# A change to a kernel

A Trainium2 kernel in raw Bass. Each change is traced through the code before it is run; then its result is given, and at the end why.

## The inputs

From the reference program:

~~~python
D_MODEL = 1024
BATCH = 1
SEQ = 512
DEPTH = 2
GRID_W = 64
CTX_LEN = 256
HEAD_DIM = 64
A_HEADS = 8
A_KV_HEADS = 2
A_GROUP = A_HEADS // A_KV_HEADS
A_BLOCK = 128
ROPE_THETA = 10000.0
B_HEADS = 8
NA_ROWS = 8
NA_COLS = 16
C_GROUPS = 4
C_GROUP_W = 128
BRANCH_W = 512
N_BRANCH = 3
D_FF = -(-8 * D_MODEL // (3 * 256)) * 256
IN_SIZES = (A_HEADS * HEAD_DIM, A_KV_HEADS * HEAD_DIM, A_KV_HEADS * HEAD_DIM,
            B_HEADS * HEAD_DIM, B_HEADS * HEAD_DIM, B_HEADS * HEAD_DIM,
            C_GROUPS * C_GROUP_W, N_BRANCH * D_MODEL)
IN_SPLITS = tuple(sum(IN_SIZES[:i + 1]) for i in range(len(IN_SIZES) - 1))
D_IN = sum(IN_SIZES)
DEEPNORM_ALPHA = (2.0 * DEPTH) ** 0.25
DEEPNORM_BETA = (8.0 * DEPTH) ** -0.25
LN_EPS = 1e-6
RMS_EPS = 1e-6
kernel_name = 'hybrid_gqa_natten_fnet_dit_block'
_drawn_inputs = setup_inputs
def setup_inputs(seed: int = 0) -> dict:
    key = jax.random.key(seed)
    ks = jax.random.split(key, 18)
    def nrm(k, shape, s):
        return jax.random.normal(k, shape, jnp.float32) * s
    D = D_MODEL
    return {
        'x': nrm(ks[0], (BATCH, SEQ, D), 1.0),
        'c': nrm(ks[1], (BATCH, D), 1.0),
        'ctx': nrm(ks[2], (BATCH, CTX_LEN, D), 1.0),
        'c_ctx': nrm(ks[3], (D,), 1.0),
        'w_ada': nrm(ks[4], (DEPTH, D, 6 * D), 0.5 * D ** -0.5),
        'b_ada': nrm(ks[5], (DEPTH, 6 * D), 0.02),
        'w_in': nrm(ks[6], (DEPTH, D, D_IN), D ** -0.5),
        'q_norm': 1.0 + nrm(ks[7], (DEPTH, HEAD_DIM), 0.02),
        'k_norm': 1.0 + nrm(ks[8], (DEPTH, HEAD_DIM), 0.02),
        'rpb': nrm(ks[9], (DEPTH, B_HEADS, 2 * NA_ROWS - 1, 2 * NA_COLS - 1), 0.2),
        'w_branch': nrm(ks[10], (DEPTH, N_BRANCH, BRANCH_W, D), BRANCH_W ** -0.5),
        'w_out': nrm(ks[11], (DEPTH, D, D), D ** -0.5 * DEEPNORM_BETA),
        'ln1_g': 1.0 + nrm(ks[12], (DEPTH, D), 0.02),
        'ln1_b': nrm(ks[13], (DEPTH, D), 0.02),
        'w_gu': nrm(ks[14], (DEPTH, D, 2 * D_FF), D ** -0.5),
        'w_down': nrm(ks[15], (DEPTH, D_FF, D), D_FF ** -0.5 * DEEPNORM_BETA),
        'ln2_g': 1.0 + nrm(ks[16], (DEPTH, D), 0.02),
        'ln2_b': nrm(ks[17], (DEPTH, D), 0.02),
    }
def setup_inputs(seed=0):
    import zlib
    import numpy as np
    out = dict(_drawn_inputs(seed))
    spreads = {}
    factors = {'ctx': 7.433,
     'c_ctx': 3.058,
     'b_ada': 5.739,
     'q_norm': 27.648,
     'k_norm': 26.454,
     'rpb': 24.152}
    for name, (base, spread) in spreads.items():
        noise = np.random.default_rng([zlib.crc32(name.encode()), seed]).standard_normal(out[name].shape)
        drawn = base * np.exp(spread * noise) if base else spread * noise
        out[name] = __import__('jax').numpy.asarray(drawn.astype(out[name].dtype))
    for name, factor in factors.items():
        out[name] = (out[name] * factor).astype(out[name].dtype)
    return out
~~~

## The kernel

This version passes the check below. Parts that the changes do not touch are left out, as marked.

~~~python
import concourse.bass as bass
from concourse import mybir
import math
import numpy as np
F32 = mybir.dt.float32
F32R = mybir.dt.float32r
I32 = mybir.dt.int32
ALU = mybir.AluOpType
ACT = mybir.ActivationFunctionType
AX = mybir.AxisListType
DEPTH = 2
D = 1024
LAT, CTX = 512, 256
P = 128
KD = D // P
LT, CT = LAT // P, CTX // P
ALLT = LT + CT
TOK = LAT + CTX
# ... lines 19 to 23 left out
BRANCH = 512
KB = BRANCH // P
# ... lines 26 to 29 left out
PARTS = ((0, 8), (8, 6), (14, 8))
# ... lines 31 to 43 left out
FILLS = 8
KEY_COPIES = 2 * 16
FILL_STEPS = 3 * KD
BIAS_HALF = BIAS_W // 2
SCORES_AT = ((0, 1024), (0, 768))
# ... lines 49 to 55 stand in the diff
ADA_WINDOWS = {"tokens_a": (16, 32), "merge_c": (32, 48)}
ADA_LOADS = {"tokens_a": {2: 3, 3: 3, 4: 3, 5: 3, 6: 3, 7: 1}, "merge_c": {3: 3, 7: 2, 8: 3, 9: 2, 10: 3, 11: 3}}
ADA_AFTER_PAIR = (4, 6, 6, 0)
ADA_BESIDE = {("gate_up", 0): (48, 4), ("down", 0): (60, 4), ("gate_up", 1): (72, 3), ("down", 1): (81, 4),
              ("gate_up", 2): (93, 1)}
# ... lines 61 to 66 left out
FIRST_EVACS = KB + KB // 2
# ... lines 68 to 76 left out
class Phase:
    def __init__(self, kind, layer, tiles, unit, units, part=None):
        self.kind, self.layer, self.tiles, self.unit, self.units, self.part = kind, layer, tiles, unit, units, part
        self.width = tiles * P
        self.first, self.chunks = 0, 0
        self.groups = ()
        self.at = {}
def plan():
    phases, unit = [], 0
    def add(kind, layer, tiles, units=0, part=None):
        nonlocal unit
        phases.append(Phase(kind, layer, tiles, unit, units, part))
        unit += units
    def add_bridge(layer, part, units):
        add("bridge", layer, LT if layer else ALLT, units, part=part)
        phases[-1].groups = GROUPS[layer, part]
    def add_part(name, layer, part, lead=0):
        first, chunks = PARTS[part]
        add(name, layer, LT if layer else ALLT, 2 * (chunks - lead) if name == "gate_up" else KD, part=part)
# ... lines 96 to 101 left out
    for layer in range(DEPTH):
        t = ALLT if layer < DEPTH - 1 else LT
# ... lines 104 to 117 left out
        add_bridge(layer, 1, 2 * KD + (KB if layer < DEPTH - 1 else 0))
    counts = {}
    for ph in phases:
        ph.at = dict(counts)
# ... lines 122 to 146 left out
        last, n = ends(ph), len(ph.groups)
# ... lines 148 to 188 left out
def build(nc, x_in, ctx_in, cond, cond_cols, w_first, w_ada, b_ada, stream, qk_gain, norm_rows, bias, ident_in,
# ... lines 190 to 201 left out
    K = 1024
# ... lines 203 to 205 left out
    h_hi = sb("h_hi", [P, KD, TOK], F32R)
    H_LO = cursor[0]
    h_lo = sb("h_lo", [P, KD, TOK], F32R)
# ... lines 209 to 231 left out
    R = cursor[0]
# ... lines 233 to 247 left out
    o_sb = sb("o_sb", [P, KB, 2, TOK], F32R, at=R)
    gates_a = sb("gates_a", [P, KD, TOK], at=R + 33 * K)
    v_b = sb("v_b", [P, KB, ALLT, 2, 2 * HD], F32R, at=R + 6 * K)
    gate_b = sb("gate_b", [P, 4, TOK], at=R + 72 * K)
# ... lines 252 to 286 left out
    ps = nc.alloc_psum_tensor("ps", [P, 8, 512], F32)
    def span(bank, width, start=0):
# ... lines 289 to 293 left out
    def product(bank, width, rows=slice(0, P)):
        return ps[rows, bank:bank + 2, 0:HALF] if width > LAT else ps[rows, bank, 0:width]
    def halves(cols, width):
        return cols.rearrange("p (a b) -> p a b", b=HALF) if width > LAT else cols
# ... lines 298 to 305 left out
    FIRST_TURNS = ((0, LAT, ps[:, 6, :]), (LAT, TOK, ps[:, 7, 0:CTX]))
# ... lines 307 to 311 left out
    def S(name):
        if name not in sems:
            sems[name] = nc.alloc_semaphore(name)
        return sems[name]
# ... lines 316 to 321 left out
    def after(ph, n=1):
        return phases[phases.index(ph) + n]
    PRIMED = ("gated", "branch_read", "merged", "projected", "silu", "hidden", "summed", "added",
              "evacuated", "ada_used")
    def at(ph, name):
        return ph.at.get(name, 0) + (PRIME if name in PRIMED else 0)
# ... lines 328 to 337 left out
    with block:
# ... lines 339 to 435 left out
        def _(pool):
# ... lines 437 to 442 left out
            def attention(ph):
# ... lines 444 to 451 left out
                def o_rest(n):
# ... lines 453 to 455 left out
                    nc.gpsimd.tensor_tensor(o_sb[:, c, 1, a:a + 2 * P], o_sum[branch][:, j, :],
                                            o_sb[:, c, 0, a:a + 2 * P].bitcast(F32), ALU.subtract).then_inc(S("o_lo"), 1)
# ... lines 458 to 491 left out
        def _(act):
# ... lines 493 to 501 left out
            def split(u, s):
# ... lines 503 to 507 left out
            def unit_done(u, s, use=None):
                act.wait_ge(S("unit_done"), u + 1)
                if use:
                    use()
                if not isinstance(u, int) or u + 2 < n_units:
                    split(u + 2, s)
# ... lines 514 to 544 left out
            def modulated(ph, g, k):
# ... lines 546 to 550 left out
                for x, y, c in by_condition(a, b):
                    some = turned_columns(ph, k, x - a, y - a)
# ... lines 553 to 556 left out
                if k % 2:
                    act.wait_ge(S("h_val"), at(ph, "h_val") + KD * g + k + 1)
                    nc.scalar.activation(h_hi[:, k, a:b], turned_columns(ph, k, 0, b - a), ACT.Copy).then_inc(S("h_hi_odd"), 1)
# ... lines 560 to 600 left out
            def tokens_a(ph):
                bridge = after(ph, -1) if ph.layer else None
                banks, u = token_banks(ph), ph.unit
                if not bridge:
                    act.wait_ge(S("h_lo"), at(ph, "h_lo"))
# ... lines 606 to 651 left out
            def value_hi(ph, t):
                nc.scalar.activation(v_b[:, :, t, :, 0:HD], ps[:, VALUE_BANKS[t], :].rearrange("p (c h d) -> p c h d", c=KB, d=HD), ACT.Copy
                                     ).then_inc(S("values_hi"), 1)
            def values(ph):
# ... lines 656 to 660 left out
                unit_done(ph.unit + 1, 1, lambda: query_parts(0, qk_bank(0, 0), 0, ph.width))
# ... lines 662 to 666 left out
            def fourier(ph):
# ... lines 668 to 674 left out
                w = FREQ_L + (FREQ_X if ph.tiles > LT else 0)
                for g in range(KB + 1):
                    if g < KB:
# ... lines 678 to 680 left out
                    if g:
                        act.wait_ge(S("mix_made"), at(ph, "mix_made") + g)
                        nc.scalar.activation(oc_hi[:, g - 1, 0:ph.width], mix[:, (g - 1) % 2, 0:ph.width], ACT.Copy
# ... lines 684 to 696 left out
            def merge_c(ph):
                nxt = after(ph)
                for n in range(12):
                    c = 2 * (n // 3) + n % 3
                    def use():
                        act.wait_ge(S("merged"), at(ph, "merged") + c - 3)
                        nc.scalar.activation(halves(gate_c[:, c % 4, 0:ph.width], ph.width), product(2 * (c % 2), ph.width), ACT.Sigmoid
                                             ).then_inc(S("gated"), 1)
# ... lines 705 to 709 left out
                    unit_done(ph.unit + n, n % 2, use if n % 3 < 2 else None)
            def merge_a(ph):
                w = ph.width
                for j in range(KD // 2):
                    for c in (2 * j, 2 * j + 1):
                        act.wait_ge(S("fill_out"), at(ph, "fill_out") - passes_to(after(ph, -1), FILLS) + passes_to(after(ph, -1), c + 1))
                        nc.scalar.activation(gates_a[:, c, 0:w], gates_a[:, c, 0:w], ACT.Sigmoid).then_inc(S("gated"), 1)
                    unit_done(ph.unit + j, j % 2)
            def merge_b(ph):
                w = ph.width
                for c in range(2):
# ... lines 721 to 733 stand in the diff
                def probs(n, i):
                    j, c = n % pairs, 2 * (n % 2) + i
                    keys = P * len(key_tiles(branch, ORDER[j][i], i))
                    act.wait_ge(S("max_ready"), at(ph, "max_ready") + 2 * n + i + 1)
                    if n > 1:
# ... lines 739 to 753 left out
                def out_hi(n):
# ... lines 755 to 757 left out
                    nc.scalar.activation(o_sb[:, h // 2, 0, a:a + 2 * P], o_sum[branch][:, j, :], ACT.Copy).then_inc(S("o_hi"), 1)
                def fill_out(f, i):
# ... lines 760 to 765 left out
                    if branch == 0 or f >= 6:
                        gates = gates_a[:, f, a:b] if branch == 0 else gate_b[:, f - 4, a:b]
                        nc.scalar.activation(gates, ps[:, bank, 0:b - a], ACT.Copy).then_inc(S("fill_out"), 1)
                    elif f % 2:
# ... lines 770 to 772 left out
                def late_slot(n, f, groups):
# ... lines 774 to 777 left out
                    if f is not None:
# ... lines 779 to 781 left out
                    if early is not None:
# ... lines 783 to 791 left out
                    if f is not None:
                        act.wait_ge(S("unit_done"), ph.unit + f + 1)
                        split(ph.unit + f + 2, f % 2)
                    if n and (n - 1) // pairs % 2:
                        out_hi(n - 1)
                    if late is not None:
# ... lines 798 to 806 left out
                elif ph.tiles > LT:
# ... lines 808 to 851 left out
            def bridge(ph):
# ... lines 853 to 867 left out
                def gated(g, c):
# ... lines 869 to 872 left out
                def consumed(g, n):
# ... lines 874 to 877 left out
                    def use():
# ... lines 879 to 931 left out
            def gate_up(ph):
                with act.Fori(0, ph.chunks // 2) as i:
                    for c in range(2):
                        def use():
# ... lines 936 to 949 left out
        def _(dve):
# ... lines 951 to 1062 left out
            def parts_of_h(ph, g):
                a, b = columns_of(ph.groups[g])
                def low(k):
                    nc.vector.tensor_tensor(h_lo[:, k, a:b], turned_columns(ph, k, 0, b - a), h_hi[:, k, a:b].bitcast(F32), ALU.subtract
                                            ).then_inc(S("h_lo"), 1)
                for k in range(0, KD, 2):
                    n = (KD * g + k) // 2 + 1
                    dve.wait_ge(S("h_val"), at(ph, "h_val") + KD * g + k + 1)
                    nc.vector.tensor_copy(h_hi[:, k, a:b], turned_columns(ph, k, 0, b - a)).then_inc(S("h_hi"), 1)
                    dve.wait_ge(S("h_hi"), at(ph, "h_hi") + n)
# ... lines 1073 to 1076 left out
            def first_mods(k):
                dve.wait_ge(S("columns"), max(k + 1, FIRST_AHEAD))
# ... lines 1079 to 1125 left out
            def modulate(ph):
                for k in range(KD):
                    for c, (a, b, some) in enumerate(FIRST_TURNS):
                        n = 2 * k + c + 1
                        dve.wait_ge(S("h_val"), at(ph, "h_val") + n)
                        nc.vector.tensor_copy(h_hi[:, k, a:b], some).then_inc(S("h_hi"), 1)
                        dve.wait_ge(S("h_hi"), at(ph, "h_hi") + n)
                        nc.vector.tensor_tensor(h_lo[:, k, a:b], some, h_hi[:, k, a:b].bitcast(F32), ALU.subtract).then_inc(S("h_lo"), 1)
# ... lines 1134 to 1214 left out
            def fourier(ph):
                for g in range(KB):
# ... lines 1217 to 1221 left out
                    if ph.tiles > LT:
# ... lines 1223 to 1228 left out
                    if ph.tiles > LT:
# ... lines 1230 to 1236 left out
            def merge_c(ph):
                w = ph.width
                def pair(chunk, c):
# ... lines 1240 to 1243 left out
                    dve.wait_ge(S("gated"), at(ph, "gated") + c + 1)
                    nc.vector.tensor_tensor(halves(chunk, w), halves(gate_c[:, c % 4, 0:w], w), product(4 + 2 * (c % 2), w), ALU.mult
# ... lines 1246 to 1249 left out
                for c in range(KD):
                    if c == KD - 2:
                        for name in start_pieces(after(ph)):
                            piece(after(ph), *name)
# ... lines 1254 to 1261 left out
            def gate_chunk(ph, c, gate, bank):
                w = ph.width
                dve.wait_ge(S("gated"), at(ph, "gated") + c + 1)
                nc.vector.tensor_tensor(halves(gate, w), halves(gate, w), product(bank, w), ALU.mult).then_inc(S("branch_read"), 1)
                dve.wait_ge(S("branch_read"), at(ph, "branch_read") + c + 1)
                nc.vector.tensor_tensor(acc[:, c, 0:w], acc[:, c, 0:w], gate, ALU.add).then_inc(S("merged"), 1)
# ... lines 1268 to 1280 stand in the diff
                    nc.vector.tensor_tensor(branch, halves(gate_b[:, (c + 2) % 4, 0:w], w), branch, ALU.mult).then_inc(S("branch_read"), 1)
                    dve.wait_ge(S("branch_read"), at(ph, "branch_read") + c + 1)
                    nc.vector.tensor_tensor(branch, halves(acc[:, c, 0:w], w), branch, ALU.add).then_inc(S("merged"), 1)
                    dve.wait_ge(S("merged"), at(ph, "merged") + c + 1)
                    nc.vector.tensor_copy(halves(y_hi[:, c, 0:w], w), branch).then_inc(S("y_split"), 1)
                    dve.wait_ge(S("y_split"), y + 1)
                    nc.vector.tensor_tensor(halves(y_lo[:, c, 0:w], w), branch, halves(y_hi[:, c, 0:w].bitcast(F32), w), ALU.subtract
                                            ).then_inc(S("y_split"), 1)
            def query_rest(c, bank, a, b, filled):
                w = b - a
                dve.wait_ge(S("fill_out"), filled)
                for x in range(2):
                    rows, other = slice(HD * x, HD * x + HD), slice(HD * (1 - x), HD * (2 - x))
                    q = q_st[1][c][x]
                    last = nc.vector.scalar_tensor_tensor(halves(q[other, a:b], w), product(bank, w, rows), QSCALE,
                                                          halves(q[rows, a:b].bitcast(F32), w), ALU.mult, ALU.subtract)
                last.then_inc(S("fill_lo"), 1)
            def key_rest(c, bank, a, b, filled):
                w = b - a
                dve.wait_ge(S("fill_out"), filled)
                for x in range(2):
                    rows, n = slice(HD * x, HD * x + HD), 2 * (c % 2) + x
                    last = nc.vector.tensor_tensor(halves(k_ll[1][rows, n, a:b], w), product(bank, w, rows),
                                                   halves(k_hh[1][rows, n, a:b].bitcast(F32), w), ALU.subtract)
                last.then_inc(S("fill_lo"), 1)
            def value_lo(ph, t):
                dve.wait_ge(S("values_hi"), at(ph, "values_hi") - ALLT + VALUE_ORDER.index(t) + 1)
                nc.vector.tensor_tensor(v_b[:, :, t, :, HD:2 * HD], ps[:, VALUE_BANKS[t], :].rearrange("p (c h d) -> p c h d", c=KB, d=HD),
                                        v_b[:, :, t, :, 0:HD].bitcast(F32), ALU.subtract).then_inc(S("values_lo"), 1)
            def values(ph):
# ... lines 1311 to 1314 left out
                query_rest(0, qk_bank(0, 0), 0, ph.width, at(ph, "fill_out") + 2)
            def attention(ph):
                pairs, branch, turns = ph.tiles // 2, ph.part, turn_order(ph)
                count = HEADS * pairs
                def maximum(n, i):
# ... lines 1320 to 1323 left out
                    if branch == 1 and t < LT:
# ... lines 1325 to 1334 left out
                        dve.wait_ge(S("max_bias"), LT * (HEADS * ph.layer + h) + 2 * j + i + 1)
# ... lines 1336 to 1499 left out
            def gate_up(ph):
                w = ph.width
# ... lines 1502 to 1504 left out
                def pair(i, ada):
                    for c in range(2):
# ... lines 1507 to 1509 left out
                        elif ada and c:
# ... lines 1511 to 1521 left out
            def down(ph):
                beside, w = ada_beside(ph), ph.width
# ... lines 1524 to 1545 left out
        def _(pe):
            def first_products(k):
                pe.wait_ge(first_ready[k], 16)
                if k > FIRST_AHEAD:
                    pe.wait_ge(S("h_lo"), 2 * (k - FIRST_AHEAD) + 2)
# ... lines 1551 to 1553 left out
            def first_turned(k):
# ... lines 1555 to 1557 left out
                last.then_inc(S("columns"), 1)
            def first_norm(ph):
                pe.wait_ge(S("cond_ready"), 1)
                for k in range(FIRST_AHEAD):
                    first_products(k)
                pe.wait_ge(S("consts"), 16 * 3)
                for k in range(FIRST_AHEAD):
                    first_turned(k)
# ... lines 1566 to 1574 stand in the diff
                        w, x = term(name, s, x_hi, x_lo)
                        tile = w[:, s, (first + k) * P:(first + k + 1) * P]
# ... lines 1577 to 1584 stand in the diff
                for k in range(k_tiles):
                    weights_ready(u, k * P)
                    ready(k)
                    for name in TERMS:
                        w, x = term(name, s, x_hi, x_lo)
                        last = nc.tensor.matmul(ps[:, bank, 0:b - a], w[:, s, k * P:(k + 1) * P], x[:, k, a:b],
                                                start=k == 0 and name == TERMS[0], stop=k == k_tiles - 1 and name == TERMS[-1])
                    between(k)
                return last
            def fixed(b, wide):
                return lambda half: ps[:, b + half, 0:HALF if wide else LAT]
            def turn_first(k, c):
                a, b, some = FIRST_TURNS[c]
                if k:
                    pe.wait_ge(S("h_lo"), 2 * (k - 1) + c + 1)
                for t in range(a // P, b // P):
                    last = nc.tensor.transpose(some[:, t * P - a:t * P - a + P], xn_first[:, t, k * P:(k + 1) * P], ident[:, :])
# ... lines 1602 to 1609 left out
            def h_ready(ph, g):
                def ready(k):
                    pe.wait_ge(S("h_lo"), at(ph, "h_lo") + KD * g + k + 1)
                return ready
            def turn_columns(ph, g):
                def between(k):
# ... lines 1616 to 1619 left out
                    if k >= 4:
                        pe.wait_ge(S("h_lo"), at(ph, "h_lo") + KD * g + k - 3)
# ... lines 1622 to 1626 left out
            def turn_rows(ph, g):
                chunks, base = ("projected", "summed")[ph.part], len(ph.groups[0]) * g
                for i, t in enumerate(ph.groups[g]):
# ... lines 1630 to 1638 left out
            def fourier_in(ph):
                for k in range(KD):
# ... lines 1641 to 1649 left out
                    pe.wait_ge(S("h_lo"), 2 * k + 2)
                    for c in range(KB):
                        if c == KB // 2 and k + 1 < KD:
# ... lines 1653 to 1656 left out
                        for name in TERMS:
                            w, x = term(name, u % 2, h_hi, h_lo)
# ... lines 1659 to 1681 left out
            def tokens_a(ph):
                banks, u, first = token_banks(ph), ph.unit, 0
                for units, tiles, cols in ((4, ph.tiles, 512), (2, ALLT, 256)):
                    def free(t):
# ... lines 1686 to 1694 left out
                        elif n < PRODUCT_BANKS:
                            pe.wait_ge(S("evacuated"), at(ph, "evacuated") - KB + n + 2)
# ... lines 1697 to 1700 left out
                    for j in range(units):
                        between = turn_columns(after(ph, -1), 1) if ph.layer and cols == 512 and j == 1 else lambda k: None
                        token_rows(u + j, j % 2, tiles, cols, banks[first:], j * per, per, free, between)
                    u += units
                    first += tiles
            def values(ph):
                pe.wait_ge(S("branch_read"), at(ph, "branch_read") - 3)
                columns(ph, ph.unit, 0, fixed(qk_bank(0, 1), True), h_hi, h_lo, KD, width=TOK).then_inc(S("unit_done"), 1)
                pe.wait_ge(S("branch_read"), at(ph, "branch_read") - 2)
                columns(ph, ph.unit + 1, 1, fixed(qk_bank(0, 0), ph.width > LAT), h_hi, h_lo, KD).then_inc(S("unit_done"), 1)
                def free(t):
                    if t < 4:
                        pe.wait_ge(S("branch_read"), at(ph, "branch_read") - 1 + t // 2)
# ... lines 1714 to 1718 left out
            def fourier(ph):
# ... lines 1720 to 1728 left out
                for g in range(KB):
                    held = [n for n in range(2 * ph.tiles) if z_bank(ph, n) in (2 * g, 2 * g + 1)]
                    pe.wait_ge(S("evacuated"), at(ph, "evacuated") + max(max(held) + 1, (g // 2 + 1) * ph.tiles))
                    for part in range(2):
                        for t in range(LT):
                            last = nc.tensor.matmul(ps[:, 2 * g + part, 0:FREQ_L],
                                                    z_sb[:, t, g, part * P:(part + 1) * P], dft_l[:, t, part, :],
                                                    start=t == 0, stop=t == LT - 1)
                        for t in range(ph.tiles - LT):
                            last = nc.tensor.matmul(ps[:, 2 * g + part, FREQ_L:FREQ_L + FREQ_X],
                                                    z_sb[:, LT + t, g, part * P:(part + 1) * P], dft_x[:, t, part, :],
                                                    start=t == 0, stop=t == CT - 1)
                    last.then_inc(S("mixed"), 1)
            def piece(ph, what, h, part):
                order = turn_order(ph)[what, h, part]
                a, b = ((0, LT), (LT, ALLT))[part]
                if order >= len(start_pieces(ph)):
                    pe.wait_ge(S("lo_out"), at(ph, "lo_out") + order - 1)
                for t in range(a, b):
                    col = P * h if what == "q" else P * KB
# ... lines 1749 to 1751 left out
            def merge_c(ph):
                nxt = after(ph)
                for n in range(12):
                    u, pair = ph.unit + n, 2 * (n // 3)
                    if n % 3 < 2:
                        pe.wait_ge(S("mix_made"), at(ph, "mix_made") - KB + 1 + n % 3)
                        pe.wait_ge(S("gated"), at(ph, "gated") + pair + n % 3 - 1)
                        columns(ph, u, n % 2, fixed(2 * (n % 3), ph.width > LAT), h_hi, h_lo, KD).then_inc(S("unit_done"), 1)
                        continue
                    pe.wait_ge(S("o_lo"), at(ph, "o_lo"))
                    if n == 11:
                        pe.wait_ge(S("rope_step"), at(nxt, "rope_step"))
                        pe.wait_ge(S("gated"), at(ph, "gated") + KD - 1)
                        for name in start_pieces(nxt)[:2]:
                            piece(nxt, *name)
                    for c in range(2):
                        pe.wait_ge(S("merged"), at(ph, "merged") + pair + c - 1)
                        last = columns(ph, u, n % 2, fixed(4 + 2 * c, ph.width > LAT), oc_hi, oc_lo, KB, first=KB * c)
                        if n == 11 and c == 0:
                            last.then_inc(S("branch_half"), 1)
                            pe.wait_ge(S("gated"), at(ph, "gated") + KD)
                            for name in start_pieces(nxt)[2:]:
                                piece(nxt, *name)
                    last.then_inc(S("unit_done"), 1)
            def o_ready(ph):
# ... lines 1777 to 1812 stand in the diff
                        last = columns(ph, u, u % 2, fixed(bank, ph.width > LAT), o_sb[:, :, 0, :], o_sb[:, :, 1, :], KB,
                                       first=KB * (c % 2), ready=o_ready(ph))
                        if c % 2 == 0:
                            last.then_inc(S("branch_half"), 1)
                    last.then_inc(S("unit_done"), 1)
            def attention(ph):
                pairs, branch, turns = ph.tiles // 2, ph.part, turn_order(ph)
                count = HEADS * pairs
                def score(n, i):
                    h, j = divmod(n, pairs)
                    t, m = ORDER[j][i], 2 * n + i
                    if branch == 0 and i == 0 and h % 2 == 0:
# ... lines 1825 to 1828 left out
                        elif j == 2:
                            pe.wait_ge(S("lo_out"), at(ph, "lo_out") + turns["q", h // 2, 1] + 1)
                    elif branch == 1 and i == 0 and j == 0 and h % 2 == 0:
# ... lines 1832 to 1836 left out
                    for part, kk in enumerate((k_hh[branch], k_ll[branch])):
# ... lines 1838 to 1843 left out
                def turn(n, g):
# ... lines 1845 to 1849 left out
                    for x, kt in enumerate(turn_groups(branch, j)[g]):
                        for i, t in sorted(enumerate(ORDER[j]), key=lambda e: e[1]):
                            tiles = key_tiles(branch, t, i)
                            if kt not in tiles:
                                continue
                            a = P * tiles.index(kt)
# ... lines 1856 to 1858 left out
                def attend(n, some):
                    h, j = divmod(n, pairs)
                    groups = turn_groups(branch, j)
                    for g in some:
# ... lines 1863 to 1865 left out
                        for x, kt in enumerate(groups[g]):
# ... lines 1867 to 1872 left out
                            for pt in (pt_lo, pt_hi):
                                last = nc.tensor.matmul(ps[:, OUT_BANK[branch], out_col:out_col + w], v, pt[branch][:, a:a + w],
                                                        start=g == 0 and x == 0 and pt is pt_lo,
                                                        stop=g == len(groups) - 1 and x == len(groups[g]) - 1 and pt is pt_hi,
                                                        skip_group_check=True)
                    if len(groups) - 1 in some:
                        last.then_inc(S("attended"), 1)
                def fill(n, part, parts=2):
                    f, steps = fill_steps(ph, n)
                    for step in steps[len(steps) * part // parts:len(steps) * (part + 1) // parts]:
# ... lines 1883 to 1887 left out
                        w, x = term(name, u % 2, h_hi, h_lo)
                        if r == 0 or r == FILL_STEPS // 2:
                            weights_ready(u, k * P)
                        if r == 0:
# ... lines 1892 to 1896 left out
                            elif branch == 0:
# ... lines 1898 to 1919 left out
                    fill(-2, 0, 1)
                    fill(-1, 0, 1)
                    pe.wait_ge(S("values_lo"), at(ph, "values_lo"))
                for n in range(count):
                    groups = range(len(turn_groups(branch, n % pairs)))
# ... lines 1925 to 1947 stand in the diff
                if shifted(ph):
                    attend(count - 1, groups)
            def bridge(ph):
                lead = ph.part == 0
                made = ("projected", "summed")[ph.part]
                x_hi, x_lo, k_tiles = (y_hi, y_lo, KD) if lead else (hid_hi, hid_lo, PARTS[-1][1])
                def ready(k):
                    if lead:
                        pe.wait_ge(S("y_split"), at(ph, "y_split") - 2 * KD + 2 * k + 2)
                    else:
                        pe.wait_ge(S("hidden_lo"), at(ph, "hidden_lo") - k_tiles + k + 1)
                def produced(g, n, between=lambda k: None):
# ... lines 1960 to 1963 left out
                    group_columns(ph.unit + m, n % 2, m % PRODUCT_BANKS, x_hi, x_lo, k_tiles, a, b, ready, between
                                  ).then_inc(S("unit_done"), 1)
                pe.wait_ge(S("gated"), at(ph, "gated"))
# ... lines 1967 to 1978 left out
                if not lead:
                    for n in range(KB):
# ... lines 1981 to 1985 left out
                        group_columns(first + n, n % 2, m % PRODUCT_BANKS, h_hi, h_lo, KD, 0, LAT,
# ... lines 1987 to 1990 left out
                for g, tiles in enumerate(ph.groups):
                    a, b = columns_of(tiles)
                    for c in range(LEAD):
# ... lines 1994 to 1998 left out
                        group_columns(u, 0, lead_bank(g, 2 * c), h_hi, h_lo, KD, a, b, h_ready(ph, g) if c == 0 else lambda k: None
# ... lines 2000 to 2006 left out
                        group_columns(u + 1, 1, lead_bank(g, 2 * c + 1), h_hi, h_lo, KD, a, b,
                                      between=turn_columns(ph, 1) if g == 0 and c == LEAD - 1 else lambda k: None
                                      ).then_inc(S("unit_done"), 1)
            def gate_up(ph):
                pe.wait_ge(S("summed"), at(ph, "summed") - 1)
                with pe.Fori(0, ph.chunks // 2) as i:
                    for c in range(2):
                        u, bank, wide = ph.unit + 4 * i + 2 * c, chunk_bank(ph, c), ph.width > LAT
# ... lines 2015 to 2017 left out
                        columns(ph, u, 0, fixed(bank, wide), h_hi, h_lo, KD).then_inc(S("unit_done"), 1)
                        pe.wait_ge(S("summed"), at(ph, "summed"))
                        pe.wait_ge(S("hidden_lo"), at(ph, "hidden_lo") + 2 * i + c - 1)
                        columns(ph, u + 1, 1, fixed(bank + 2, wide), h_hi, h_lo, KD).then_inc(S("unit_done"), 1)
            def down(ph):
                chunks = PARTS[ph.part][1]
                def ready(k):
                    pe.wait_ge(S("hidden_lo"), at(ph, "hidden_lo") - chunks + k + 1)
                with pe.Fori(0, KD // 2) as i:
                    for s in range(2):
                        pe.wait_ge(S("summed"), at(ph, "summed") + 2 * i + s - 1)
                        columns(ph, ph.unit + 2 * i + s, s, fixed(2 * s, ph.width > LAT), hid_hi, hid_lo, chunks,
                                ready=ready).then_inc(S("unit_done"), 1)
# ... lines 2031 to 2048 left out
def latent_keys(branch, t):
    if t >= LT:
        return []
    return list(range(LT)) if branch == 0 else [FIRST_BLOCK[t] + b for b in range(BIAS_KEYS[t] // P)]
def key_tiles(branch, t, i):
    ctx, lat = [LT + c for c in range(CT)], latent_keys(branch, t)
    return ctx + lat if i and branch else lat + ctx
def key_runs(branch, t, i):
# ... lines 2057 to 2060 left out
    runs.append((LAT, TOK, 0 if i and branch else len(lat) * P))
# ... lines 2062 to 2064 left out
def turn_groups(branch, j):
    if j == 2:
        return ((LT, LT + 1),)
    if branch == 0:
        return ((LT, LT + 1), (0, 1), (2, 3))
    return ((LT, LT + 1), ((0, 1), (2, 3))[j], ((2,), (1,))[j])
def turn_width(branch, j, g):
    return 2 * P * len(turn_groups(branch, j)[g]) if g < 2 or branch == 0 else P
def start_pieces(ph):
    if ph.part:
        return []
    return [("k", 0, 0), ("q", 0, 0), ("k", 0, 1)] + [("q", 0, 1)] * (ph.tiles > LT)
# ... lines 2077 to 2080 left out
    for c, first in ((1, 2 * pairs - 3), (2, 4 * pairs - 3), (3, 4 * pairs)):
# ... lines 2082 to 2086 left out
    return order if order < len(start_pieces(ph)) else TURN_BANK[ph.part] + order % 2
def turn_order(ph):
    pairs = ph.tiles // 2
    names = start_pieces(ph) + slot_pieces(ph, -1)
    for n in range(HEADS * pairs):
# ... lines 2092 to 2097 stand in the diff
    if ph.tiles > LT or ph.part and f < 6 and f % 2:
        return ((0, HALF), (HALF, TOK))
    return ((0, LAT),)
def passes_to(ph, f):
    return sum(len(fill_passes(ph, n)) for n in range(f))
# ... lines 2103 to 2108 left out
def first_pass_ended(ph, n, late):
    f, part = divmod(n + 2, ph.tiles // 2)
    if part == 1 and f < FILLS and len(fill_passes(ph, f)) == 2 and late == (ph.tiles > LT):
# ... lines 2112 to 2119 left out
    tiles = [row * GRID_W + block * WIN + col for block in range(GRID_W // WIN)]
    for block in (2, 3):
        tiles[block] = np.where(col == 0, tiles[block], LAT - tiles[3 - block])
    return np.concatenate(tiles)
def context_order():
    first = np.arange(P)
# ... lines 2126 to 2132 left out
def lay_stream(w_in, w_branch, w_out, w_gu, w_down):
    units = []
    for l in range(DEPTH):
        w = w_in[l]
        qa, ka, va, qb, kb, vb, uc, gz = np.split(w, np.cumsum((512, 128, 128, 512, 512, 512, 512)), axis=1)
        def gates(b):
            return feature_units(gz[:, b * D:(b + 1) * D])
        def branches(b):
            return w_branch[l, b].reshape(KB, P, KD // 2, 2, P).transpose(2, 1, 3, 0, 4).reshape(KD // 2, P, UNIT * P)
        units.append(feature_units(uc) if l else token_units(uc, BRANCH))
        units.append(token_units(qa, 512))
        units.append(token_units(np.concatenate([ka, va], 1), 256))
        for j in range(KD // 2):
            units.extend((gates(2)[2 * j:2 * j + 2], branches(2)[j:j + 1]))
        units.append(gates(0))
        units.append(branches(0))
        queries, keys = feature_units(qb), feature_units(kb)
        units.extend((keys[:1], queries[:1]))
# ... lines 2151 to 2159 stand in the diff
        def gates_and_ups(first, end):
            return np.stack([gate[first:end], up[first:end]], 1).reshape(2 * (end - first), P, UNIT * P)
        units.extend((gates_and_ups(0, LEAD),) * 2)
        for n, (first, count) in enumerate(PARTS):
            units.append(gates_and_ups(first + LEAD * (n == 0), first + count))
# ... lines 2165 to 2167 left out
            units.extend((part,) * (1 + (n == len(PARTS) - 1)))
    return np.concatenate(units, 0)
def lay_bias(rpb):
    out = np.full((DEPTH, HEADS, P, BIAS_W), MASKED, rpb.dtype)
    rows, cols = np.divmod(latent_order().reshape(LT, P), GRID_W)
# ... lines 2173 to 2183 left out
def shape_tables():
# ... lines 2185 to 2190 left out
    for half, where in enumerate((pos // GRID_W, pos % GRID_W)):
# ... lines 2192 to 2205 left out
    dft_lat = dft_lat.reshape(LT, P, 2, FREQ_L).transpose(1, 0, 2, 3)
# ... lines 2207 to 2226 left out
def program(nc, arrays):
# ... lines 2228 to 2230 left out
    out = nc.dram_tensor("out_x", (LT, P, D), F32, kind="ExternalOutput").ap()
# ... lines 2232 to 2244 left out
~~~

## The check

Each version is built for the chip and then run in the instruction-level simulator with its race detector on. The run must end, and the outputs must be finite and agree with the reference within bounds. A version can fail by a data race, a semaphore race, a deadlock, NaN or inf, wrong values, a read of memory that it has not written, or a refusal by the build. The simulator fills memory that was never written with NaN and refuses most reads of bytes that still belong to an earlier tile. The race detector takes semaphore waits and drains, with what follows from them, as order. Queue order serves between TensorE's matmuls and transposes, except in the row-tile case below; on another engine it does not order a compute instruction's write after an earlier compute instruction's read, whatever the distance. It also counts as data races, when nothing orders them, two engines on one PSUM bank and 32-partition quadrant, reads included; two matmuls from different row tiles of one tiling mode into one bank and quadrant; and two Pool instructions in which different Q7 cores both read or both write the same 16 partitions, the cores being counted from each operand's start partition. A wait on an engine's compute instruction covers its earlier compute instructions. Most reads of SBUF or PSUM bytes last written under another tensor's name are refused, padding included.

## Change 1, to the kernel above

~~~diff
--- before.py
+++ after.py
@@ -49,7 +49,8 @@
 TURN_BANK, OUT_BANK, FILL_BANK = (4, 3), (6, 5), (7, 6)
 TURNED_BANK, ROWS_BANK = (4, 5, 6, 7), (4, 6)
 PRODUCT_BANKS = 3
-MERGE_BANKS = (2, 0, 4, 6)
+MERGE_BANKS = ((7, 2, 0, 4), (6, 2, 0, 4))
+MERGE_B_UNITS = (1, 0, 2, 3, 4, 5, 6, 7, 8, 9)
 VALUE_BANKS = (4, 5, 6, 7, 2, 3)
 VALUE_ORDER = (2, 3, 4, 5, 0, 1)
 PRIME = 8
@@ -721,13 +722,13 @@
                     act.wait_ge(S("fill_out"), at(ph, "fill_out") - passes_to(after(ph, -1), FILLS) + passes_to(after(ph, -1), 7 + c))
                     g = gate_b[:, c + 2, 0:w]
                     nc.scalar.activation(g, g, ACT.Sigmoid).then_inc(S("gated"), 1)
-                for n in range(10):
-                    c = 2 + 2 * (n // 3) + n % 3 - 1
+                for n, m in enumerate(MERGE_B_UNITS):
+                    c = 2 + 2 * (m // 3) + m % 3 - 1
                     def use():
                         act.wait_ge(S("merged"), at(ph, "merged") + c - 3)
-                        nc.scalar.activation(halves(gate_b[:, (c + 2) % 4, 0:w], w), product(2 * (c % 2), w), ACT.Sigmoid
+                        nc.scalar.activation(halves(gate_b[:, (c + 2) % 4, 0:w], w), product(merge_gate_bank(c), w), ACT.Sigmoid
                                              ).then_inc(S("gated"), 1)
-                    unit_done(ph.unit + n, n % 2, use if n % 3 else None)
+                    unit_done(ph.unit + n, n % 2, use if m % 3 else None)
             def attention(ph):
                 pairs, branch, turns = ph.tiles // 2, ph.part, turn_order(ph)
                 count = HEADS * pairs
@@ -1268,13 +1269,13 @@
             def merge_a(ph):
                 for c in range(KD):
                     dve.wait_ge(S("unit_done"), ph.unit + c // 2 + 1)
-                    gate_chunk(ph, c, gates_a[:, c, 0:ph.width], MERGE_BANKS[c % 4])
+                    gate_chunk(ph, c, gates_a[:, c, 0:ph.width], MERGE_BANKS[ph.tiles > LT][c % 4])
             def merge_b(ph):
                 w = ph.width
                 for c in range(KD):
                     branch, y = product(6 - 2 * (c % 2), w), at(ph, "y_split") + 2 * c
                     if c % 2:
-                        dve.wait_ge(S("unit_done"), ph.unit + 3 * (c // 2) + 1)
+                        dve.wait_ge(S("unit_done"), ph.unit + MERGE_B_UNITS.index(3 * (c // 2)) + 1)
                     else:
                         dve.wait_ge(S("branch_half"), at(ph, "branch_half") + c // 2 + 1)
                     dve.wait_ge(S("gated"), at(ph, "gated") + c + 1)
@@ -1566,9 +1567,9 @@
             def weights_ready(u, col):
                 if col in (0, HALF_UNIT):
                     pe.wait_ge(S("lo_made"), 2 * u + 1 + col // HALF_UNIT)
-            def columns(ph, u, s, bank, x_hi, x_lo, k_tiles, first=0, ready=lambda k: None, width=None):
+            def columns(ph, u, s, bank, x_hi, x_lo, k_tiles, first=0, ready=lambda k: None, width=None, some=None, sides=(0, 1)):
                 wide = (width or ph.width) > LAT
-                for k in range(k_tiles):
+                for k in range(k_tiles) if some is None else some:
                     weights_ready(u, (first + k) * P)
                     ready(k)
                     for name in TERMS:
@@ -1577,8 +1578,9 @@
                         start = k == 0 and name == TERMS[0]
                         stop = k == k_tiles - 1 and name == TERMS[-1]
                         split = HALF if wide else LAT
-                        last = nc.tensor.matmul(bank(0), tile, x[:, k, 0:split], start=start, stop=stop)
-                        if wide:
+                        if 0 in sides:
+                            last = nc.tensor.matmul(bank(0), tile, x[:, k, 0:split], start=start, stop=stop)
+                        if wide and 1 in sides:
                             last = nc.tensor.matmul(bank(1), tile, x[:, k, HALF:TOK], start=start, stop=stop)
                 return last
             def group_columns(u, s, bank, x_hi, x_lo, k_tiles, a, b, ready=lambda k: None, between=lambda k: None):
@@ -1777,36 +1779,56 @@
                 def ready(k):
                     pe.wait_ge(S("o_lo"), at(ph, "o_lo") - (KB - 1 - k) * (ph.tiles // 2))
                 return ready
-            def after_attention(ph, branch, bank):
+            def after_attention(ph, branch, bank, count=2):
                 first = (0, TURN_BANK[branch], OUT_BANK[branch], FILL_BANK[branch], 8)
                 for name, a, b in zip(("probs", "lo_out", "folded", "fill_out"), first, first[1:]):
-                    if a < bank + 2 and b > bank:
+                    if a < bank + count and b > bank:
                         pe.wait_ge(S(name), at(ph, name))
+            def merge_a_part(ph, c, some, sides=(0, 1)):
+                wide = ph.width > LAT
+                return columns(ph, ph.unit + c // 2, (ph.unit + c // 2) % 2, fixed(MERGE_BANKS[wide][c % 4], wide), o_sb[:, :, 0, :],
+                               o_sb[:, :, 1, :], KB, first=KB * (c % 2), ready=o_ready(ph), some=some, sides=sides)
+            def merge_a_early(ph, c):
+                wide = ph.width > LAT
+                after_attention(ph, 0, 7 if c == 0 else MERGE_BANKS[wide][c], 1)
+                merge_a_part(ph, c, range(KB - 1), (1,) if c == 0 and wide else (0, 1))
             def merge_a(ph):
+                wide = ph.width > LAT
+                merge_a_early(ph, 2)
+                if wide:
+                    after_attention(ph, 0, 6)
+                    merge_a_part(ph, 0, range(KB - 1), (0,))
                 for c in range(KD):
-                    u, bank = ph.unit + c // 2, MERGE_BANKS[c % 4]
-                    if c < 4:
-                        after_attention(ph, 0, bank)
-                    else:
+                    if c == 3:
+                        after_attention(ph, 0, MERGE_BANKS[wide][3])
+                    elif c > 3:
                         pe.wait_ge(S("branch_read"), at(ph, "branch_read") + c - 3)
-                    last = columns(ph, u, u % 2, fixed(bank, ph.width > LAT), o_sb[:, :, 0, :], o_sb[:, :, 1, :], KB, first=KB * (c % 2),
-                                   ready=o_ready(ph))
+                    last = merge_a_part(ph, c, range(KB - 1, KB) if c < 3 else None)
                     if c % 2:
                         last.then_inc(S("unit_done"), 1)
+            def merge_b_early(ph, some):
+                if some[0] == 0:
+                    after_attention(ph, 1, merge_gate_bank(2))
+                return columns(ph, ph.unit, ph.unit % 2, fixed(merge_gate_bank(2), ph.width > LAT), h_hi, h_lo, KD, some=some)
             def merge_b(ph):
-                for n in range(10):
+                for n, m in enumerate(MERGE_B_UNITS):
                     u = ph.unit + n
-                    if n % 3:
-                        c = 2 + 2 * (n // 3) + n % 3 - 1
+                    if n == 0:
+                        merge_b_early(ph, range(6, KD)).then_inc(S("unit_done"), 1)
+                        continue
+                    if m % 3:
+                        c = 2 + 2 * (m // 3) + m % 3 - 1
                         if c < 4:
                             after_attention(ph, 1, 2 * (c % 2))
                         else:
                             pe.wait_ge(S("gated"), at(ph, "gated") + c - 1)
                         columns(ph, u, u % 2, fixed(2 * (c % 2), ph.width > LAT), h_hi, h_lo, KD).then_inc(S("unit_done"), 1)
                         continue
-                    for c in (2 * (n // 3), 2 * (n // 3) + 1):
+                    for c in (2 * (m // 3), 2 * (m // 3) + 1):
                         bank = 6 - 2 * (c % 2)
-                        if c < 2:
+                        if c == 0:
+                            pe.wait_ge(S("gated"), at(ph, "gated") + 3)
+                        elif c == 1:
                             after_attention(ph, 1, bank)
                         else:
                             pe.wait_ge(S("y_split"), at(ph, "y_split") + 2 * c - 2)
@@ -1925,23 +1947,32 @@
                     if n + 1 < count:
                         score(n + 1, 0)
                         score(n + 1, 1)
+                    cover = count - 1 - n
                     if shifted(ph):
+                        if cover == 0:
+                            merge_b_early(after(ph), range(3, 4))
                         if n:
                             attend(n - 1, range(len(turn_groups(branch, (n - 1) % pairs))))
                         fill(n, 0)
                         for g in groups[:2]:
                             turn(n, g)
                         fill(n, 1)
+                        if cover < 2:
+                            merge_b_early(after(ph), (range(4, 6), range(0, 3))[cover])
                         for g in groups[2:]:
                             turn(n, g)
                         continue
                     for g in groups[:2]:
                         turn(n, g)
                     fill(n, 0)
+                    if cover == 1:
+                        merge_a_early(after(ph), 0)
                     for g in groups[2:]:
                         turn(n, g)
                     for name in slot_pieces(ph, n):
                         piece(ph, *name)
+                    if cover == 0:
+                        merge_a_early(after(ph), 1)
                     attend(n, groups[:2])
                     fill(n, 1)
                     attend(n, groups[2:])
@@ -2092,6 +2123,8 @@
         names += [("p", n, g) for g in range(len(turn_groups(ph.part, n % pairs)))]
         names += slot_pieces(ph, n)
     return {name: i for i, name in enumerate(names)}
+def merge_gate_bank(c):
+    return 6 if c == 2 else 2 * (c % 2)
 def shifted(ph):
     return ph.part == 1
 def fill_passes(ph, f):
@@ -2151,9 +2184,11 @@
         units.append(token_units(vb, 512))
         for c in range(1, KB):
             units.extend((queries[c:c + 1], keys[c:c + 1]))
-        units.append(gates(1)[:2])
+        units.append(gates(1)[:3])
         units.append(branches(1)[:1])
-        for j in range(1, KD // 2):
+        units.append(gates(1)[3:4])
+        units.append(branches(1)[1:2])
+        for j in range(2, KD // 2):
             units.extend((gates(1)[2 * j:2 * j + 2], branches(1)[j:j + 1]))
         units.extend((feature_units(w_out[l]),) * 2)
         gate, up = feature_units(w_gu[l][:, :D_FF]), feature_units(w_gu[l][:, D_FF:])
~~~

### Trace

1. Hunks in order.
   - `MERGE_BANKS` goes from (2,0,4,6) to (7,2,0,4) for narrow and (6,2,0,4) for wide. `MERGE_B_UNITS` swaps the first two merge_b units.
   - ACT merge_b takes chunk numbers from m and reads the gate at `merge_gate_bank(c)` (bank 6 for c=2).
   - DVE merge_a reads the new banks. DVE merge_b waits through `MERGE_B_UNITS.index`.
   - `columns` gains `some` and `sides`.
   - `after_attention` gains `count`. `merge_a_part`, `merge_a_early` and `merge_b_early` are new. PE merge_a and merge_b are rewritten.
   - PE attention calls the early parts in its last two slots.
   - `merge_gate_bank` is defined, and `lay_stream` reorders gates(1) and branches(1).

2. Stream order. Fills f=6,7 of attention part 1 take gates(1)[0:2]. Merge_b then runs m=1 (gate chunk 2), m=0 (branches 0), m=2 (gate chunk 3), m=3 (branches 1), then 4,5 | 6 and so on. The new layout gives gates[2], branches[0], gates[3], branches[1], then gates[4:6], branches[2], and so on. Unit for unit they agree.

3. DVE merge_b waits. For c=1, index(0)=1, so the wait is unit+2. For c=3, index(3)=3, so unit+4. For c=7, index(9)=9, so unit+10. Each names the unit that holds that branch chunk. For c=0 it uses `branch_half`, which PE still increments for even c.

4. Does bank 6 clash between gate chunk 2 and branch chunk 0? PE waits for `gated` at at+3 before branch 0. ACT increments `gated` twice in its leading loop and a third time after reading gate chunk 2. That wait is exact. Gate chunk 3 goes to bank 2. Gate chunk 4 goes to bank 0 after gated at+3. No overlap is left there.

5. Early merge_b. With `after_attention(ph, 1, 6)`, first=(0,3,5,6,8), so only `fill_out` is awaited. At n=count-2, `divmod(n+2, pairs)` gives f=8, so every fill was issued in earlier slots. k order: range(0,3) at cover 1, (3,4) then (4,6) at cover 0, and (6,8) in merge_b. Start falls at k=0 and stop at k=7. The ACT lines that place the last fill evacuation are left out, and nothing printed makes it depend on PE work after this wait.

6. Early merge_a, chunk 0. Wide: sides (1,) writes bank 7 with k=0..2 after `fill_out`. Side 0 (bank 6) comes in merge_a after `folded`, and k=3 then closes both halves. Narrow: bank 7 alone, as `fixed` gives bank b for half 0. Chunk 1 (banks 2,3) and chunk 2 (banks 0,1) wait for `probs`. Chunk 3 (banks 4,5) waits for `lo_out`. `o_ready(2)` asks for at minus tiles//2, which is the outputs of heads 4 and 5, finished before the last slots. Start/stop pairs are complete for c=0,1,2.

7. Later chunks in merge_a. c=4 reuses chunk 0's bank and waits for branch_read at+1. c=5 waits at+2 before bank 2, c=6 waits at+3 before bank 0, c=7 waits at+4 before bank 4. The spacing of four matches the rotation within this phase.

8. The next user of these banks is `values`, whose units (keys[:1], queries[:1], vb) follow branches(0) in the stream. Its PE code is unchanged:
   `pe.wait_ge(S("branch_read"), at(ph, "branch_read") - 3)` then `columns(... fixed(qk_bank(0, 1), True) ... width=TOK)`;
   then at-2 and `qk_bank(0, 0)`; then `free(t)` with `- 1 + t // 2` for VALUE_BANKS 4,5,6,7.
   Merge_a raises `branch_read` once per chunk, eight times. So at-3 means chunks 0..4 are read, at-2 chunk 5, at-1 chunk 6, and at chunk 7.

9. Old placement, wide: chunk 4 in 2,3; chunk 5 in 0,1; chunk 6 in 4,5; chunk 7 in 6,7. `qk_bank` is left out, but its value can be derived. At at-3, chunks 5, 6 and 7 could still be unread in 0,1,4,5,6,7. Only the pair 2,3 was free in the passing code, so the two-bank key product stands in 2,3. At at-2, the query product can add 0,1. Tiles 0,1 (banks 4,5) match at-1, and tiles 2,3 (banks 6,7) match at. Every wait fits the old rotation exactly.

10. New placement, wide: chunk 4 in 6,7; chunk 5 in 2,3; chunk 6 in 0,1; chunk 7 in 4,5. At at-3 PE writes the key product into 2,3, but chunk 5's reader `nc.vector.tensor_tensor(halves(gate, w), halves(gate, w), product(bank, w), ALU.mult)` on 2,3 is only counted by at-2. At at-2 PE writes the query product into 0,1, while chunk 6's read is only counted by at-1.

11. Does another wait close it?
   - PE's last merge_a wait, c=7, is at_merge_a+4, covering chunks 0..3 only.
   - DVE's queue order is no help. The increment that satisfies at-3 is chunk 4's multiply, which precedes chunk 5's.
   - `weights_ready` waits on `lo_made`. The printed DVE merge_a holds only `unit_done` and `gate_chunk`, so it raises no `lo_made`. ACT's merge_a waits only for `fill_out` and `unit_done` before splitting the next units. Those waits order PE and ACT work, not chunk 5's DVE read. The Pool side is left out.
   - `h_hi` and `h_lo` are long complete.
   Nothing printed orders the pair.

12. Could timing hide it? DVE may well finish chunk 5 while PE computes chunks 6 and 7, so values could come out right. Between two engines the detector counts only ordering through waits and drains, with what follows from them. The Trainium skill's PSUM page asks for semaphore guards per bank and quadrant, and gives a TensorE write against a VectorE read there as a collision. Both span all four quadrants.

13. Layer 1, narrow: chunk 5 is in bank 2 and chunk 6 in bank 0, so the same two pairs are open again. For values tile 0 in bank 4, the wait at-1 does not cover chunk 7 unless tiles 2,3 come first. The token order line is left out.

14. Weighing. The early products, unit swap and gate bank hold on the printed lines. The bank rotation of merge_a moved by one place, while the `values` waits still count the old one. The first meeting is layer 0: the key product into banks 2,3 against DVE's read of chunk 5. It is unordered on every schedule. No deadlock appears before it. The forecast is a data race on PSUM.

Verdict before the run: it fails with a data race (chance of passing: 8 in 100).

### Result

The version failed with a data race.

~~~text
PsumBankConflict: PSUM bank conflict (core 0): PE WRITE(ps) and the earlier DVE READ(ps) both use PSUM bank 2, partitions 0-31, and nothing orders them: the earlier instruction is DVE instruction #522 and engine PE is only synchronized with DVE instructions through #520.
Prior Instruction I-8055 : DVE TensorTensor wait:S[gated]>=22 out=[dt.float32@gates_a_91_set+3840:[[6144, 128], [1, 768]]] in=[dt.float32@gates_a_91_set+3840:[[6144, 128], [1, 768]], dt.float32@ps_set+1024:[[4096, 128], [512, 2], [1, 384]]] op=AluOpType.mult  update:S[branch_read]++1
Current Instruction I-14409 :  PE Matmult wait:S[lo_made]>=69 out=[dt.float32@ps_set+1024:[[4096, 128], [1, 384]]] in=[dt.float32r@h_hi_52_set:[[6144, 128], [1, 384]], dt.float32r@w_lo_51_set:[[2048, 128], [1, 128]]] start_tensor_calc=True stop_tensor_calc=False tile_size=(128, 128) tile_position=(0, 0) 
~~~

## Trying a fix

Steps 8 to 10 found this fault. DVE #522, reading `gates_a` at 3840 = 5 * 768, is chunk 5's multiply on bank 2 (`ps` + 1024). The PE write there is `values`' key product; DVE coverage through #520 is chunk 4's multiply. The three waits must follow the new rotation.

~~~diff
--- before.py
+++ after.py
@@ -1707,11 +1707,11 @@
                     first += tiles
             def values(ph):
-                pe.wait_ge(S("branch_read"), at(ph, "branch_read") - 3)
+                pe.wait_ge(S("branch_read"), at(ph, "branch_read") - 2)
                 columns(ph, ph.unit, 0, fixed(qk_bank(0, 1), True), h_hi, h_lo, KD, width=TOK).then_inc(S("unit_done"), 1)
-                pe.wait_ge(S("branch_read"), at(ph, "branch_read") - 2)
+                pe.wait_ge(S("branch_read"), at(ph, "branch_read") - 1)
                 columns(ph, ph.unit + 1, 1, fixed(qk_bank(0, 0), ph.width > LAT), h_hi, h_lo, KD).then_inc(S("unit_done"), 1)
                 def free(t):
                     if t < 4:
-                        pe.wait_ge(S("branch_read"), at(ph, "branch_read") - 1 + t // 2)
+                        pe.wait_ge(S("branch_read"), at(ph, "branch_read"))
                     else:
                         pe.wait_ge(S("fill_out"), at(ph, "fill_out") + 1)
~~~

The key product now waits for chunk 5, the query product, likely in banks 0 and 1, for chunk 6, and value tiles 0 to 3 for chunk 7. DVE's `merge_a` needs only earlier PE units and gates, so the later waits should close no cycle. The same counts serve the narrow layer. The early part of `merge_b` has not yet been reached, and its left-out neighbours could hide a second fault; that is the main doubt. Chance of passing: 83 in 100.

The patched version passed the check.

The first of the three later waits closes the reported pair, and the pass bears that out; no second fault showed; the patched version was not run on a chip. The patch cures the fault and keeps the new rotation. The key product can then no longer start while chunk 5 is unread, as it could before change 1. In layer 0, tiles 2 and 3 keep a wait for chunk 7, though chunk 4 stood in their banks. The query product's banks rest on left-out `qk_bank`, and no run tested each of the three waits alone.

## Why change 1 failed

The rule is in the message and on the PSUM page of the Trainium skill: a TensorE write and a VectorE read of one bank and quadrant must be ordered, by a semaphore wait or by what follows from one. Before the change, the counts in `values` named the last reader of each bank. A chip is exposed too: by a collision when the two accesses overlap, or by chunk 5's product being overwritten before DVE has read it. It was not run there.

The trace in hindsight. The cause reached is the real one. Steps 8 to 10 decided it by setting the counts at-3 and at-2 beside the new banks. The result settles step 9's derived value, that the first `values` product stands in bank 2, and step 11's doubt about the unseen Pool lines: nothing orders the pair.

The second pair, the query product into 0-1 against chunk 6, was not reported; the patched version waits for that read too. Step 13 left the token order open; its loop is left out. The patched wait of tiles 0 to 3 does not depend on that order. Step 5 also leaned on left-out ACT lines; the patched version's pass shows no deadlock there.

To carry over. When a phase's PSUM bank rotation changes, list which chunk last stands in each bank and recount every wait of the next phase that uses an offset such as `at(...) - 3`. A rotation that is sound inside its own phase can still break the hand-over.
